# A change to a kernel

A Trainium2 kernel in raw Bass. Each change is traced through the code before it is run; then its result is given, and at the end why.

## The inputs

From the reference program:

~~~python
D_MODEL = 2048
BATCH = 1
SEQ = 128
DEPTH = 1
DEC_BATCH = 1
DEC_SEQ = 256
PAST_LEN = 128
GRID_W = 64
HEAD_DIM = 128
Q_BLOCK = 128
EPS = 1e-6
ROPE_THETA = 10000.0
DA_HEADS = 4
DA_DH = HEAD_DIM // 2
LRU_WIDTH = 512
LRU_BLOCKS = 4
LRU_BS = LRU_WIDTH // LRU_BLOCKS
LRU_C = 8.0
CONV_W = 4
CONV_LEFT = 2
NA_HEADS = 4
NA_ROWS = 8
NA_COLS = 16
GQA_Q_HEADS = 4
GQA_KV_HEADS = 2
IN_SPLITS = (DA_HEADS * HEAD_DIM, DA_HEADS * HEAD_DIM, DA_HEADS * HEAD_DIM,
             LRU_WIDTH, LRU_WIDTH,
             NA_HEADS * HEAD_DIM, NA_HEADS * HEAD_DIM, NA_HEADS * HEAD_DIM,
             GQA_Q_HEADS * HEAD_DIM, GQA_KV_HEADS * HEAD_DIM, GQA_KV_HEADS * HEAD_DIM)
IN_WIDTH = sum(IN_SPLITS)
MIX_WIDTH = DA_HEADS * HEAD_DIM + LRU_WIDTH + NA_HEADS * HEAD_DIM + GQA_Q_HEADS * HEAD_DIM
FFN_HIDDEN = ((8 * D_MODEL // 3 + 255) // 256) * 256
kernel_name = "hybrid_diffusion_parallel_heads_step"
~~~

The reference program's inputs, by name, type and shape:

~~~text
x_prompt: float32 [1, 128, 2048]
x_sample: float32 [1, 256, 2048]
cache_diff_kv: float32 [1, 1, 2, 128, 4, 128]
state_rglru: float32 [1, 1, 2, 512]
cache_na_kv: float32 [1, 1, 2, 128, 4, 128]
cache_gqa_kv: float32 [1, 1, 2, 128, 2, 128]
c: float32 [1, 2048]
c_ctx: float32 [2048]
w_mod: float32 [1, 2048, 12288]
b_mod: float32 [1, 12288]
norm_g: float32 [1, 4, 2048]
w_in: float32 [1, 2048, 5120]
diff_lambda_w: float32 [1, 4, 64]
lru_conv_w: float32 [1, 4, 512]
lru_conv_b: float32 [1, 512]
lru_gate_w: float32 [1, 2, 2, 4, 128, 128]
lru_gate_b: float32 [1, 2, 2, 512]
lru_lambda: float32 [1, 2, 512]
na_rpb: float32 [1, 4, 15, 31]
gqa_qk_g: float32 [1, 2, 128]
w_out: float32 [1, 2048, 2048]
w_ffn_in: float32 [1, 2048, 11264]
w_ffn_out: float32 [1, 5632, 2048]
~~~

## The kernel

This version passes the check below. Parts that the changes do not touch are left out, as marked.

~~~python
from contextlib import ExitStack
import numpy as np
import concourse.bass as bass
from concourse import mybir
F32 = mybir.dt.float32
F32R = mybir.dt.float32r
ALU = mybir.AluOpType
ACT = mybir.ActivationFunctionType
AX_X = mybir.AxisListType.X
P = 128
D = 2048
CTX, LAT = 128, 256
TB = (CTX + LAT) // P
T = CTX + LAT
KD = D // P
NC = 512
KG = 4
HD = 128
IN_W = 5120
IN_N = IN_W // NC
FFN = 5632
FFN_N = FFN // NC
FK = FFN // P
# ... lines 24 to 26 left out
GRID_W = 64
BX, DQ, BG, DK, DV, AQ, AK, AV, CQ, CK, CV = 0, 512, 1024, 1536, 1792, 2048, 2560, 3072, 3584, 4096, 4608
IN_BLOCKS = [3, 8, 4, 9, 0, 1, 2, 5, 6, 7]
RAW = 6
RING = 2
HK = KG // 2
KH = KD // 2
KG2 = FK // KG
EARLY = 4
IN_STEPS = IN_N * KG
# ... lines 37 to 43 stand in the diff
    if s < IN_STEPS:
        return ("in",) + in_step(s)
    if s < STEPS:
# ... lines 47 to 65 stand in the diff
N_TILES = len(PLAN)
TILE = {key: t for t, key in enumerate(PLAN)}
GEMM_NO, MOD_NO = {}, {}
# ... lines 69 to 75 stand in the diff
UNITS = [(kind, h, tb) for kind, h in HEADS for tb in range(TB)]
NU = len(UNITS)
# ... lines 78 to 85 left out
    for hd, (kind, h) in enumerate(HEADS):
# ... lines 87 to 90 left out
        for tb in range(TB):
# ... lines 92 to 115 left out
K_SLOT = [0, 0, 1, 1] + [hd % 2 for hd in range(4, 12)]
# ... lines 117 to 119 left out
NA_OFF = 3
NA_RHO = 7
PADW = 48 + 31 + 48
# ... lines 123 to 128 stand in the diff
    RW0 = X0 + TB * D * 4
    HI0 = RW0 + RAW * KG * NC * 4
    H0 = HI0 + RING * KG * NC * 4
    U0 = H0 + 2 * KD * T * 4
    P0 = U0 + FK * T * 4
    def at(name, shape, off, dt=F32):
        return nc.alloc_sbuf_tensor_at(name, shape, dt, offset=base + off)
    x_sb = at("x_sb", [P, TB, D], X0)
    xT = at("xT", [P, KD, T], X0)
# ... lines 138 to 156 left out
    raw = at("raw", [P, RAW, KG, NC], RW0)
    whi = at("whi", [P, 2 * RING, HK * NC], HI0, F32R)
    wlo = at("wlo", [P, 2 * RAW, HK * NC], RW0, F32R)
    h_hi = at("h_hi", [P, KD, T], H0, F32R)
    h_lo = at("h_lo", [P, KD, T], H0 + KD * T * 4, F32R)
    j_hi = [at(f"j_hi{s}", [P, KG, T], H0 + s * 12288, F32R) for s in range(2)]
    j_lo = [at(f"j_lo{s}", [P, KG, T], H0 + s * 12288 + 6144, F32R) for s in range(2)]
    y2 = at("y2", [P, TB, D], H0 + KD * T * 4)
    ppad = at("ppad", [GRID_W, 4 * NA_RHO, PADW], H0 + 34816)
    sq = at("sq", [P, KD, T], U0)
    xnT = at("xnT", [P, KD, T], U0 + 12288)
    ysq = at("ysq", [P, 4 * TB, NC], U0 + 12288)
# ... lines 169 to 174 stand in the diff
    rows2 = at("rows2", [P, P], U0 + 57856)
    silu = at("silu", [P, 2, 2, KD], U0 + 58368)
    U = at("U", [P, IN_N, TB, NC], U0)
    pool_t = at("pool_t", [P, 768], U0 + 61440)
    gw = at("gw", [P, 4, P], U0 + 64512)
# ... lines 180 to 185 stand in the diff
    pc2 = at("pc2", [P, P], P0 + 1536)
    modc = at("modc", [P, 96, 2], P0 + 2048)
    stat = at("stat", [P, 2 * KD + 30], P0 + 2816)
    modrow = at("modrow", [P, NC], P0 + 3072)
    diag = at("diag", [P, KG, P], P0 + 3072)
# ... lines 191 to 198 left out
    hb, sp4 = small("hb", 16), small("sp4", 8)
# ... lines 200 to 204 left out
    spt = small("spt", 32)
    NG, CW, CB, GB, LL, ST = 0, 64, 80, 84, 100, 108
    with ExitStack() as ctx:
        ps = [ctx.enter_context(nc.psum_tensor(f"ps{b}", [P, NC], F32)) for b in range(8)]
        sem = lambda name: ctx.enter_context(nc.semaphore(name))
        raw_in = [sem(f"raw_in{s}") for s in range(RAW)]
        w_hi, w_lo, w_used, m_used = sem("w_hi"), sem("w_lo"), sem("w_used"), sem("m_used")
        par_in, par2_in, x_in, tab_in = sem("par_in"), sem("par2_in"), sem("x_in"), sem("tab_in")
        xp_zero = sem("xp_zero")
        sp_a, sp_e = sem("sp_a"), sem("sp_e")
        par_t, par_cp = sem("par_t"), sem("par_cp")
# ... lines 216 to 222 stand in the diff
        l_setup, gw_in = sem("l_setup"), sem("gw_in")
        l_tr, l_xp, l_xc = sem("l_tr"), sem("l_xp"), sem("l_xc")
        l_gate, l_tanh, l_q, l_a, l_tq = sem("l_gate"), sem("l_tanh"), sem("l_q"), sem("l_a"), sem("l_tq")
        l_s, l_mu = sem("l_s"), sem("l_mu")
        l_g1, l_g2, l_gg, l_y = sem("l_g1"), sem("l_g2"), sem("l_gg"), sem("l_y")
        dch, pch = sem("dch"), sem("pch")
# ... lines 229 to 234 left out
        t_ps, t_cp, pv_ps, o_ev = sem("t_ps"), sem("t_cp"), sem("pv_ps"), sem("o_ev")
        rc_ok, ss_ok, ra_ok, oa_sc = sem("rc_ok"), sem("ss_ok"), sem("ra_ok"), sem("oa_sc")
        cv_ps, cv_hi, cv_lo = sem("cv_ps"), sem("cv_hi"), sem("cv_lo")
        dg_ok, g_ps, y_part, y_add, y_cp, y_g = (sem(n) for n in ("dg_ok", "g_ps", "y_part", "y_add", "y_cp", "y_g"))
        y_sq, o_ps, x1_ok, x1_in = sem("y_sq"), sem("o_ps"), sem("x1_ok"), sem("x1_in")
        out_st, gate_ok = sem("out_st"), sem("gate_ok")
# ... lines 241 to 246 stand in the diff
            return U[:, col // NC, tb, col % NC:col % NC + w]
        def u3(col, w):
            return U[:, col // NC, :, col % NC:col % NC + w]
# ... lines 250 to 273 left out
        def used(*key):
            return 2 * GEMM_NO[TILE[key]] + 2
# ... lines 276 to 286 left out
        def xt_bank(k):
            return 3 + k % 5
        @block.sync
        def _(sp):
            sp.dma_start(rows1[0:16, :], c.rearrange("a (k p) -> (a k) p", p=P)).then_inc(par_in, 16)
            sp.dma_start(rows1[16:32, :], c_ctx.rearrange("(k p) -> k p", p=P)).then_inc(par_in, 16)
            sp.dma_start(rows1[32:128, :], b_mod.rearrange("a (k p) -> (a k) p", p=P)).then_inc(par_in, 16)
            sp.dma_start(ident[:, :], ident_d).then_inc(par_in, 16)
            for t in range(N_TILES):
# ... lines 296 to 301 stand in the diff
                    i = GATES_AT[PLAN[t]]
                    if i:
                        sp.wait_ge(l_gate, 4 * i)
                    sp.dma_start(gw[:, :, :], gate_w.rearrange("a d g n c e -> (a n) c (d g) e")[i]).then_inc(gw_in, 16)
                sp.dma_start(raw[:, t % RAW].rearrange("p k n -> p (k n)"), wst[t]).then_inc(raw_in[t % RAW], 16)
            for tb in range(TB):
                for b in range(2):
                    part = slice(D // 2 * b, D // 2 * (b + 1))
                    sp.wait_ge(fin, 2 * tb + b + 1)
                    sp.dma_start(y_p[0, :, part] if tb == 0 else y_s[0, (tb - 1) * P:tb * P, part], x_sb[:, tb, part]).then_inc(out_st, 16)
# ... lines 312 to 322 stand in the diff
                                         ACT.Copy).then_inc(w_hi, 1)
# ... lines 324 to 343 left out
            for src in (norm_g.rearrange("a j (k p) -> (a j k) p", p=P),
# ... lines 345 to 349 left out
                act.dma_start(rows2[row:row + src.shape[0], :], src).then_inc(par2_in, 16)
                row += src.shape[0]
            act.wait_ge(par_t, 1)
            nc.scalar.activation(pc1[:, :], ps[4][:, 0:128], ACT.Copy).then_inc(par_cp, 1)
# ... lines 354 to 359 stand in the diff
            nc.scalar.activation(spt[:, 8:16], spt[:, 0:8], ACT.Exp, scale=-1.0).then_inc(sp_e, 1)
            act.wait_ge(x_in, 16)
            for q in range(4):
                nc.scalar.activation(sq[:, KG * q:KG * q + KG, :], xT[:, KG * q:KG * q + KG, :], ACT.Square).then_inc(sq_done, 1)
            def h_high(ks, done, src):
# ... lines 365 to 374 stand in the diff
                if i:
                    act.wait_ge(l_gg, i)
                nc.scalar.activation(XP[:, 2:2 + CTX], ps[4][:, 0:CTX], ACT.Copy)
                nc.scalar.activation(XP[:, 2 + L0:2 + L0 + LAT], ps[4][:, CTX:T], ACT.Copy)
                nc.scalar.activation(BGT[:, 0:T], ps[5][:, 0:T], ACT.Copy).then_inc(l_xp, 1)
# ... lines 380 to 384 left out
            def lru_gates(i):
                for g in range(4):
                    d, kind = g % 2, g // 2
                    act.wait_ge(l_gate, i * 4 + g + 1)
                    nc.scalar.activation((RT, II)[kind][d][:, 0:LW], ps[4 + g][:, 0:LW], ACT.Tanh,
                                         bias=hb[:, i + 8 * d + 4 * kind:i + 8 * d + 4 * kind + 1],
# ... lines 391 to 489 left out
            for s in range(STEPS):
                i, phase = (s - EARLY * KG) // 3, (s - EARLY * KG) % 3
                lru = 0 <= i < 4
                m, kgs = mod_tiles(s)
# ... lines 494 to 497 left out
                hi(*step_key(s + 1))
                if s == EARLY * KG:
                    act.wait_ge(l_setup, 2)
# ... lines 501 to 507 stand in the diff
                    lru_gates(i)
# ... lines 509 to 525 left out
            def y_out(y, n, last):
                act.wait_ge(w_used, last)
                for tb in range(TB):
                    b = ps[3 * (n % 2) + tb]
                    nc.scalar.activation(y[:, tb, n * NC:(n + 1) * NC], b[:, :], ACT.Copy).then_inc(y_cp, 1)
                    ins = nc.scalar.activation(b[:, :], b[:, :], ACT.Square, scale=D ** -0.5,
                                               accum_out=yss[:, 4 * tb + n:4 * tb + n + 1])
                ins.then_inc(y_done, 1)
            gap(STEPS - 1, 2)
            for tb in range(TB):
                for b in range(2):
                    act.wait_ge(x1_ok, 2 * tb + b + 1)
# ... lines 538 to 548 stand in the diff
            for n in range(4):
                for q in range(KG2):
                    hi("down", n, q)
                    v = n * KG2 + q
# ... lines 553 to 559 stand in the diff
                    if q == 1 and n:
                        y_out(y2, n - 1, used("down", n - 1, KG2 - 1))
            act.wait_ge(w_used, used("down", 3, 1))
            act.wait_ge(g_ps, 16)
            for j in range(2):
                nc.scalar.activation(gate_sb[:, j, :], ps[7 - j][:, :], ACT.Copy).then_inc(gate_ok, 1)
            for tb in range(TB):
                act.wait_ge(o_ps, tb + 1)
                nc.scalar.activation(ysd[:, tb, :], ps[3 + tb][:, :], ACT.Square, scale=D ** -0.5,
                                     accum_out=yss[:, 4 * tb + 3:4 * tb + 4]).then_inc(y_sq, 1)
        @block.tensor
        def _(pe):
            def halves(t):
                g = GEMM_NO[t]
                for b in range(2):
                    pe.wait_ge(w_lo, 2 * g + b + 1)
                    yield b, whi[:, 2 * (g % RING) + b], wlo[:, 2 * (t % RAW) + b]
# ... lines 577 to 618 left out
            def bank_freed(s, tb):
# ... lines 620 to 634 left out
                else:
                    pe.wait_ge(y_add, TB * (s - IN_STEPS - OUT_N - 1) + tb + 1)
            def rows_ready(s, k):
                if s < IN_STEPS:
                    pe.wait_ge(h_ls, k + 1)
                elif s < IN_STEPS + OUT_N:
# ... lines 641 to 648 stand in the diff
                for tb in range(TB):
                    bank_freed(s, tb)
                    xs = slice(tb * P, (tb + 1) * P)
                    acc = ps[in_bank(s, tb)][:, :]
                    for b, wh, wl in parts:
                        for kk in range(HK):
                            k = KG * kg + HK * b + kk
                            cols = slice(kk * NC, (kk + 1) * NC)
# ... lines 657 to 686 left out
            nc.tensor.matmul(ps[0][:, 0:T], ones[:, :], sq[:, 0, :], start=True, stop=True).then_inc(ms_ps, 1)
            mod_turn(0)
            for kg in range(KG):
# ... lines 690 to 699 stand in the diff
                    for e in (13, 15):
# ... lines 701 to 776 left out
            def turn_back(kind, h):
                c = CONV_NO[kind, h]
                if c:
                    pe.wait_ge(cv_lo, c)
                if kind == "D":
                    pe.wait_ge(o_ev, TB * (h + 1))
                elif kind == "A":
                    pe.wait_ge(oa_sc, TB * (h + 1))
                else:
# ... lines 786 to 793 stand in the diff
            def gain_bank(idx):
                return (4 + 2 * (idx // 2 % 2) + idx % 2) if idx < 8 else 7 - idx % 2
            def gains(idx):
                pe.wait_ge(dg_ok, idx + 1)
# ... lines 798 to 801 left out
                elif idx < 8:
# ... lines 803 to 809 stand in the diff
                    if what == "V":
                        values(n)
                    elif what == "P":
# ... lines 813 to 815 left out
                    elif what == "Q":
                        queries_turn(n)
                    else:
# ... lines 819 to 825 stand in the diff
                if g >= TB * (STEPS - OUT_N) and g % TB < 2:
# ... lines 827 to 836 stand in the diff
                    lru_turn(i)
# ... lines 838 to 841 left out
            pe.wait_ge(xn_done, 4 + TB)
            for k in range(5):
                x_transpose(k)
            def up(k, bank, w, xs, first, last):
# ... lines 846 to 850 left out
            first = [list(halves(TILE[("up", 0, part)])) for part in range(2)]
# ... lines 852 to 861 left out
            for f in range(1, FK):
                for part in range(2):
                    if f >= 4 and part == 0:
                        pe.wait_ge(h3_ok, f - 3)
                    for b, wh, wl in halves(TILE[("up", f, part)]):
                        for k in range(KH * b, KH * b + KH):
                            ins = up_k(k, 2 * (f % 4) + part, wh, wl)
                        ins.then_inc(w_used, 1)
            for n in range(4):
                if n >= 2:
                    pe.wait_ge(y_done, n - 1)
# ... lines 873 to 880 stand in the diff
                    rows_tile(("down", n, q), q, 3 * (n % 2), j_hi[v % 2], j_lo[v % 2], FK - 1)
# ... lines 882 to 884 left out
        def _(dve):
            count = [0]
            def link(ins):
                count[0] += 1
# ... lines 889 to 898 stand in the diff
            dve.wait_ge(silu_t, 1)
# ... lines 900 to 922 stand in the diff
            link(V.tensor_tensor(sq[:, 0:4, :], sq[:, 0:4, :], sq[:, 8:12, :], ALU.add))
# ... lines 924 to 932 left out
            for tb in range(TB):
# ... lines 934 to 942 stand in the diff
                link(V.tensor_reduce(modc[:, k0:k0 + 4, :], ps[mod_bank(m)][:, :].rearrange("p (f j c) -> p f c j", f=4, j=KG)[:, :, 0:2, :],
                                     AX_X, ALU.add))
                V.tensor_tensor(modc[:, k0:k0 + 4, :], modc[:, k0:k0 + 4, :],
                                pc1[:, 32 + k0:36 + k0].unsqueeze(2).to_broadcast([P, 4, 2]), ALU.add).then_inc(mod_col, 1)
            def gain(k0, j, one, ks=range(KD)):
                a, n = ks[0], len(ks)
                g = pc2[:, NG + KD * j + a:NG + KD * j + a + n].unsqueeze(2).to_broadcast([P, n, 2])
                m = modc[:, k0 + a:k0 + a + n, :]
                if one:
# ... lines 952 to 984 stand in the diff
                    if tb < TB - 1:
                        dve.wait_ge(acc_ps, 2 * ENDS[s] + tb + 1)
                    else:
                        dve.wait_ge(w_used, used("in", n, kg))
# ... lines 989 to 1091 left out
            def gap(s, tb):
# ... lines 1093 to 1109 left out
                if g in CONV:
                    kind, h = CONV[g]
                    dve.wait_ge(cv_hi, CONV_NO[kind, h] + 1)
# ... lines 1113 to 1122 stand in the diff
                for tb in range(TB):
                    dve.wait_ge(y_cp, 3 * n + tb + 1)
                    V.tensor_tensor(y[:, tb, n * NC:(n + 1) * NC], y[:, tb, n * NC:(n + 1) * NC],
                                    ps[7 if tb == 0 else 6][:, :], ALU.mult).then_inc(y_g, 1)
            def y1_gate(n, tb):
# ... lines 1128 to 1134 stand in the diff
                m, kgs = mod_tiles(s)
# ... lines 1136 to 1141 stand in the diff
                        y1_gate(n - 1, tb)
                if lru and phase == 0:
# ... lines 1144 to 1157 stand in the diff
                    lru_decay(i)
                if lru and phase == 2:
                    lru_scan(i)
                if s in (IN_STEPS - 2, IN_STEPS - 1):
                    for b in range(2 * (s % 2), 2 * (s % 2) + 2):
                        dve.wait_ge(mb_hi, b + 1)
                        V.tensor_tensor(h_lo[:, 4 + b, :].rearrange("p (t f) -> p t f", f=P), u3(BX + b * P, P),
# ... lines 1165 to 1174 stand in the diff
                    diagonal(G_M, n + 1, 1, 2 * n + 2)
            dve.wait_ge(x1_in, 32)
# ... lines 1177 to 1185 left out
            def norm_diagonal(tb):
# ... lines 1187 to 1189 left out
                V.tensor_scalar(diag[:, tb, :], ident[:, :], xrs[:, tb:tb + 1], None, ALU.mult).then_inc(xn_done, 1)
# ... lines 1191 to 1193 left out
            norm_diagonal(0)
            residual(2)
# ... lines 1196 to 1202 stand in the diff
                dve.wait_ge(s_tanh, f + 1)
# ... lines 1204 to 1219 stand in the diff
                        diagonal(G_F, n, 1 if q == 3 else 0, 8 + 2 * n + (q == 6))
            dve.wait_ge(gate_ok, 2)
            dve.wait_ge(y_g, 21)
            for tb in range(TB):
                dve.wait_ge(y_sq, 12 + tb + 1)
                V.tensor_tensor(y2[:, tb, 3 * NC:], ps[3 + tb][:, :], gate_sb[:, 0 if tb == 0 else 1, :], ALU.mult).then_inc(y_g, 1)
# ... lines 1226 to 1232 left out
        def _(pool):
            G = nc.gpsimd
            count = [0]
            def link(ins):
                count[0] += 1
                ins.then_inc(pch, 1)
                pool.wait_ge(pch, count[0])
# ... lines 1240 to 1244 left out
            G.memset(stat[:, 2 * KD:], 0.0).then_inc(stat_z, 1)
            link(G.memset(ppad[:, :, :], 0.0))
            for h in range(4):
                src = bass.AP(tensor=na_rpb.tensor, offset=(h * 15 + 4) * 31, ap=[[0, GRID_W], [31, NA_RHO], [1, 31]])
# ... lines 1249 to 1254 stand in the diff
            G.memset(XP[:, :], 0.0).then_inc(xp_zero, 1)
            pool.dma_start(tables[:, :], tables_d).then_inc(tab_in, 16)
            pool.dma_start(gbc[:, :, :].rearrange("p j d -> p (j d)"),
                           bass.AP(tensor=qk_g.tensor, offset=0, ap=[[0, P], [1, 2 * HD]])).then_inc(tab_in, 16)
# ... lines 1259 to 1261 left out
            def halves(v, left):
                n = v.shape[-1]
                while n > left:
                    n //= 2
                    link(G.tensor_tensor(v[:, :, 0:n], v[:, :, 0:n], v[:, :, n:2 * n], ALU.add))
# ... lines 1267 to 1373 left out
            for tb in range(TB):
                r = xrs[:, tb:tb + 1]
                pool.wait_ge(sq_done, 4 + 2 * tb + 1)
                link(G.tensor_scalar(r, xsh[:, 2 * tb:2 * tb + 1], 1.0, EPS, ALU.mult, ALU.add))
# ... lines 1378 to 1383 stand in the diff
                pool.wait_ge(y_sq, 12 + tb + 1)
# ... lines 1385 to 1390 left out
def weight_tiles(w_mod, w_in, w_out, w_ffn_in, w_ffn_out):
# ... lines 1392 to 1394 left out
    def chunk(w, n):
        return w[:, P * n:P * (n + 1)].reshape(KD, P, P).transpose(1, 0, 2).reshape(P, KD * P)
    out = np.empty((N_TILES, P, KG * NC), w_mod.dtype)
# ... lines 1398 to 1403 stand in the diff
            out[t] = rows(w_out, a, b)
        elif kind == "up":
            out[t] = chunk(w_ffn_in, FK + a if b == 0 else a)
# ... lines 1407 to 1441 left out
~~~

## The check

Each version is built for the chip and then run in the instruction-level simulator with its race detector on. The run must end, and the outputs must be finite and agree with the reference within bounds. A version can fail by a data race, a semaphore race, a deadlock, NaN or inf, wrong values, a read of memory that it has not written, or a refusal by the build. The simulator fills memory that was never written with NaN and refuses most reads of bytes that still belong to an earlier tile.

## Change 1, to the kernel above

~~~diff
--- before.py
+++ after.py
@@ -37,7 +37,8 @@
 OUT_N = D // NC
 OUT_KG = [1, 3, 0, 2]
 STEPS = IN_STEPS + OUT_N * KG
-MOD_ORDER = [4, 0, 5, 1, 6, 2, 7, 3] + list(range(8, 24))
+MOD_ORDER = [4, 0, 5, 1, 6, 2, 7, 3] + list(range(8, 20))
+GATE_F = 4
 def in_step(s):
     return (s % EARLY, s // EARLY) if s < EARLY * KG else (s // KG, s % KG)
 def step_key(s):
@@ -47,19 +48,19 @@
         return ("out", s % OUT_N, OUT_KG[(s - IN_STEPS) // OUT_N])
     return ("up", 0, 0)
 def mod_tiles(s):
-    if s < IN_STEPS:
-        m, first = 2 + s // 2, s % 2 * 2
-        return m, [] if s == 0 else [0, 1, 2, 3] if s == 1 else [first, first + 1]
-    if s - IN_STEPS in (2, 3, 4, 5):
-        m, first = 22 + (s - IN_STEPS - 2) // 2, s % 2 * 2
-        return m, [first, first + 1]
-    return 0, []
+    m, first = 2 + s // 2, s % 2 * 2
+    if s == 0 or m >= len(MOD_ORDER):
+        return 0, []
+    return m, [0, 1, 2, 3] if s == 1 else [first, first + 1]
 def tile_plan():
     plan = [("mod", m, kg) for m in range(2) for kg in range(KG)]
     for s in range(STEPS):
         m, kgs = mod_tiles(s)
         plan += [("mod", m, kg) for kg in kgs] + [step_key(s)]
-    plan += [("up", f, part) for f in range(FK) for part in range(2)]
+    for f in range(FK):
+        plan += [("up", f, part) for part in range(2)]
+        if GATE_F <= f < GATE_F + KD:
+            plan.append(("gate", f - GATE_F, 0))
     plan += [("down", n, q) for n in range(D // NC) for q in range(KG2)]
     return plan
 PLAN = tile_plan()
@@ -69,7 +70,7 @@
 for _t, _key in enumerate(PLAN):
     if _key[0] == "mod":
         MOD_NO[_t] = len(MOD_NO)
-    else:
+    elif _key[0] != "gate":
         GEMM_NO[_t] = len(GEMM_NO)
 SH_M, SC_M, G_M, SH_F, SC_F, G_F = (KD * j for j in range(6))
 HEADS = [("D", h) for h in range(4)] + [("A", h) for h in range(4)] + [("C", h) for h in range(4)]
@@ -123,6 +124,7 @@
 def build(nc, wst, xt_d, x_p, x_s, cdiff, state, cna, cgqa, c, c_ctx, b_mod, norm_g, lam_w, conv_w,
           conv_b, gate_w, gate_b, lru_lam, na_rpb, qk_g, ident_d, tables_d,
           y_p, y_s, o_diff, o_state, o_na, o_gqa):
+    silu_d = nc.dram_tensor("silu_rows", (2 * KD, P), F32, kind="Internal").ap()
     rpb_pad = nc.dram_tensor("rpb_pad", (GRID_W, 4 * NA_RHO * PADW), F32, kind="Internal").ap()
     base = (nc.sbuf_base + 31) // 32 * 32
     X0 = 0
@@ -169,6 +171,7 @@
     dump = at("dump", [P, 2 * TB, D // 2], H0)
     ysd = at("ysd", [P, TB, NC], U0)
     gate_sb = at("gate_sb", [P, 2, NC], U0 + 8192)
+    diag_b = at("diag_b", [P, KG, P], U0 + 43008)
     dg3 = at("dg3", [P, TB, P], U0 + 2 * TB * D * 4)
     dsel = at("dsel", [P, TB, P], U0 + 2 * TB * D * 4 + 1536)
     rows1 = at("rows1", [P, P], U0 + 57344)
@@ -180,6 +183,9 @@
     y1 = [at(f"y1_{n}", [P, TB, NC], off) for n, off in enumerate((U0, U0 + 61440, U0 + 6144, U0 + 36864))]
     y1p = y1[0:3] + [at("y1p_3", [P, TB, NC], X0 + 16384)]
     h3T = at("h3T", [P, FK, T], U0)
+    srow = at("srow", [2 * KD, P], U0 + 58880)
+    sbc = at("sbc", [P, 2, D], U0 + 51200)
+    product = at("product", [P, D], U0 + 43008)
     ident = at("ident", [P, P], P0)
     ones = at("ones", [P, P], P0 + 512)
     pc1 = at("pc1", [P, P], P0 + 1024)
@@ -216,7 +222,7 @@
         silu_t, stat_ok = sem("silu_t"), sem("stat_ok")
         sq_done, rs_done, xn_done = sem("sq_done"), sem("rs_done"), sem("xn_done")
         sq_sum, ms_ps, ms_ok, dg3_ok, rb_ps = sem("sq_sum"), sem("ms_ps"), sem("ms_ok"), sem("dg3_ok"), sem("rb_ps")
-        xt_ps = sem("xt_ps")
+        xt_ps, xs_ok = sem("xt_ps"), sem("xs_ok")
         h_f, h_hs, h_ls = sem("h_f"), sem("h_hs"), sem("h_ls")
         stat_z, mod_row, mod_tr = sem("stat_z"), sem("mod_row"), sem("mod_tr")
         mod_col, acc_ps, part_a, part_d, u_done, y_done = (sem(n) for n in ("mod_col", "acc_ps", "part_a", "part_d", "u_done", "y_done"))
@@ -241,6 +247,7 @@
         s_tanh, s_silu, h3_ok = sem("s_tanh"), sem("s_silu"), sem("h3_ok")
         jh, jl = sem("jh"), sem("jl")
         fin = sem("fin")
+        srow_t, srow_ok, srow_w, sbc_in, dot_ok = (sem(n) for n in ("srow_t", "srow_ok", "srow_w", "sbc_in", "dot_ok"))
         stored = sem("stored")
         block = ctx.enter_context(nc.Block())
         def u1(tb, col, w):
@@ -296,6 +303,8 @@
                 if t >= RAW:
                     if t - RAW in GEMM_NO:
                         sp.wait_ge(w_used, 2 * GEMM_NO[t - RAW] + 2)
+                    elif PLAN[t - RAW][0] == "gate":
+                        sp.wait_ge(dot_ok, 2 * PLAN[t - RAW][1] + 2)
                     else:
                         sp.wait_ge(m_used, MOD_NO[t - RAW] + 1)
                 if PLAN[t] in GATES_AT:
@@ -312,11 +321,11 @@
             sp.wait_ge(out_st, 2 * TB * 16)
         @block.scalar
         def _(act):
-            def hi(*key):
+            def hi(*key, bs=(0, 1)):
                 t = TILE[key]
                 g = GEMM_NO[t]
                 act.wait_ge(raw_in[t % RAW], 16 * (t // RAW + 1))
-                for b in range(2):
+                for b in bs:
                     if g >= RING:
                         act.wait_ge(w_used, 2 * (g - RING) + b + 1)
                     nc.scalar.activation(whi[:, 2 * (g % RING) + b], raw[:, t % RAW, HK * b:HK * b + HK].rearrange("p k n -> p (k n)"),
@@ -354,6 +363,8 @@
             act.wait_ge(par_cp, 1)
             nc.scalar.activation(silu[:, 0].rearrange("p j k -> p (j k)"), pc1[:, 0:32], ACT.Tanh,
                                  scale=0.5).then_inc(silu_t, 1)
+            act.wait_ge(par_in, 64)
+            nc.scalar.activation(srow[:, :], rows1[0:2 * KD, :], ACT.Tanh, scale=0.5).then_inc(srow_t, 1)
             act.wait_ge(par_t, 2)
             nc.scalar.activation(pc2[:, 0:116], ps[5][:, 0:116], ACT.Copy).then_inc(par_cp, 1)
             act.wait_ge(sp_a, 1)
@@ -365,10 +376,18 @@
                 for k in ks:
                     act.wait_ge(h_f, done + k + 1)
                     nc.scalar.activation(h_hi[:, k, :], src[:, k, :], ACT.Copy).then_inc(h_hs, 1)
+            def h_shift(g):
+                act.wait_ge(xs_ok, g + 1)
+                act.wait_ge(mod_col, 2 * g + 2)
+                for k in range(KG * g, KG * g + KG):
+                    nc.scalar.activation(h_hi[:, k, 0:CTX], xT[:, k, 0:CTX], ACT.Identity, bias=modc[:, SH_M + k, 1:2])
+                    nc.scalar.activation(h_hi[:, k, CTX:T], xT[:, k, CTX:T], ACT.Identity,
+                                         bias=modc[:, SH_M + k, 0:1]).then_inc(h_hs, 1)
             rows_out(0)
             rows_out(1)
-            hi("in", *in_step(0))
-            h_high(range(0, 4), 0, xT)
+            hi("in", *in_step(0), bs=(0,))
+            h_shift(0)
+            hi("in", *in_step(0), bs=(1,))
             def lru_in(i):
                 act.wait_ge(l_tr, i + 1)
                 act.wait_ge(xp_zero, 1)
@@ -501,7 +520,7 @@
                 if s < EARLY:
                     part_out(s)
                 if s % 4 == 3 and s < 12:
-                    h_high(range(s + 1, s + 5), 0, xT)
+                    h_shift(s // 4 + 1)
                 if lru and phase == 0:
                     lru_in(i)
                 if lru and phase == 1:
@@ -538,11 +557,13 @@
                     nc.scalar.activation(dump[:, 2 * tb + b, :], x_sb[:, tb, D // 2 * b:D // 2 * (b + 1)], ACT.Square,
                                          scale=D ** -0.5, accum_out=xsh[:, 2 * tb + b:2 * tb + b + 1]).then_inc(sq_done, 1)
             hi("up", 0, 1)
-            h_high(range(KD), KD, xnT)
+            h_high(range(KD), 0, xnT)
             for f in range(FK):
                 if f + 1 < FK:
                     hi("up", f + 1, 0)
                 act.wait_ge(w_used, used("up", f, 0))
+                if f == 28:
+                    act.wait_ge(dot_ok, 2 * KD)
                 nc.scalar.activation(h3T[:, f, :], ps[2 * (f % 4)][:, 0:T], ACT.Tanh, scale=0.5).then_inc(s_tanh, 1)
                 if f + 1 < FK:
                     hi("up", f + 1, 1)
@@ -553,7 +574,7 @@
                     if n == 0:
                         act.wait_ge(h3_ok, KG * q + KG)
                     if v < 2:
-                        act.wait_ge(w_used, used("up", FK - 1, 1))
+                        act.wait_ge(w_used, used("up", FK - 1, 1) - 1 + v)
                     else:
                         act.wait_ge(w_used, used("down", (v - 2) // KG2, (v - 2) % KG2))
                     nc.scalar.activation(j_hi[v % 2][:, :, :], h3T[:, KG * q:KG * q + KG, :], ACT.Copy).then_inc(jh, 1)
@@ -641,8 +662,27 @@
                     pe.wait_ge(mb_lo, k - 3)
                 else:
                     pe.wait_ge(cv_lo, {3: 4, 0: 8, 2: 12}[k // KG])
+            def first_tile():
+                for b, wh, wl in halves(TILE[step_key(0)]):
+                    for tb in range(TB):
+                        xs = slice(tb * P, (tb + 1) * P)
+                        for kk in range(HK):
+                            k = HK * b + kk
+                            cols = slice(kk * NC, (kk + 1) * NC)
+                            if tb == 0:
+                                pe.wait_ge(h_ls, k + 1)
+                            nc.tensor.matmul(ps[tb][:, :], h_hi[:, k, xs], wh[:, cols], start=(k == 0), stop=False)
+                            nc.tensor.matmul(ps[tb][:, :], h_lo[:, k, xs], wh[:, cols], start=False, stop=False)
+                            ins = nc.tensor.matmul(ps[tb][:, :], h_hi[:, k, xs], wl[:, cols], start=False, stop=(k == KG - 1))
+                        if tb == TB - 1:
+                            ins.then_inc(w_used, 1)
+                        elif b:
+                            ins.then_inc(acc_ps, 1)
             def step_tile(s, mid, gap):
                 kg = step_key(s)[2]
+                if s == 0:
+                    first_tile()
+                    return
                 parts = list(halves(TILE[step_key(s)]))
                 alone = s < EARLY * KG or s >= IN_STEPS
                 first, last = alone or kg == 0, alone or kg == KG - 1
@@ -690,10 +730,9 @@
                 mod_tile(1, kg)
                 if kg == 0:
                     pe.wait_ge(dg3_ok, 1)
-                    nc.tensor.matmul(ps[1][:, 0:T], ones[:, :], dg3[:, :, :].rearrange("p t n -> p (t n)"),
+                    nc.tensor.matmul(ps[6][:, 0:T], ones[:, :], dg3[:, :, :].rearrange("p t n -> p (t n)"),
                                      start=True, stop=True).then_inc(rb_ps, 1)
             mod_turn(1)
-            pe.wait_ge(xn_done, 4)
             pe.wait_ge(par_cp, 2)
             def lru_turn(i):
                 if i == 0:
@@ -786,8 +825,6 @@
                     pe.wait_ge(o_ev, C0 + TB * (h + 1))
                 if (kind, h) == ("D", 0):
                     pe.wait_ge(st_cp, 1)
-                if (kind, h) == ("A", 0):
-                    pe.wait_ge(mod_col, 24)
                 for tb in range(TB):
                     ins = nc.tensor.transpose(ps[3][:, tb * P:(tb + 1) * P], u1(tb, QCOL[kind] + h * HD, HD), ident[:, :])
                 ins.then_inc(cv_ps, 1)
@@ -803,7 +840,8 @@
                     pe.wait_ge(y_g, 3 * (n - 1))
                 else:
                     pe.wait_ge(y_g, 3 * n)
-                nc.tensor.matmul(ps[gain_bank(idx)][:, :], ones[:, :], diag[:, :, :].rearrange("p f n -> p (f n)"),
+                src = diag_b if idx < 8 and idx % 2 else diag
+                nc.tensor.matmul(ps[gain_bank(idx)][:, :], ones[:, :], src[:, :, :].rearrange("p f n -> p (f n)"),
                                  start=True, stop=True).then_inc(g_ps, 1)
             def gap(g):
                 for what, n in GAPS[g]:
@@ -819,7 +857,7 @@
                         scores(n)
                 if g == TB * IN_STEPS - 1:
                     pe.wait_ge(l_y, 4)
-                    pe.wait_ge(mod_col, 22)
+                    pe.wait_ge(mod_col, 20)
                     nc.tensor.transpose(ps[3][0:8, 0:P], stc[:, :], ident[:, :]).then_inc(st_t, 1)
                 if g in CONV:
                     turn_back(*CONV[g])
@@ -827,10 +865,10 @@
                     gains(2 * (g // TB - STEPS + OUT_N) + g % TB)
             for s in range(STEPS):
                 m, kgs = mod_tiles(s)
-                if m >= 22 and kgs and kgs[0] == 0:
-                    pe.wait_ge(cv_lo, 4)
                 for kg in kgs:
                     mod_tile(m, kg)
+                if s == 1:
+                    pe.wait_ge(xn_done, 4)
                 step_tile(s, m if KG - 1 in kgs else None, gap)
                 i, phase = (s - EARLY * KG + 1) // 3, (s - EARLY * KG + 1) % 3
                 if 0 <= i < 4 and phase == 0:
@@ -873,8 +911,8 @@
                 for q in range(KG2):
                     v = n * KG2 + q
                     pe.wait_ge(jl, v + 1)
-                    if v == 0:
-                        pe.wait_ge(h3_ok, FK)
+                    if v < 2:
+                        pe.wait_ge(h3_ok, FK - 2 + 2 * v)
                     if v == 4 * KG2 - 1:
                         last_tile(("down", n, q), q, 3 * (n % 2), j_hi[v % 2], j_lo[v % 2], FK - 1)
                         break
@@ -889,10 +927,10 @@
                 ins.then_inc(dch, 1)
                 dve.wait_ge(dch, count[0])
             V = nc.vector
-            def lo(*key):
+            def lo(*key, bs=(0, 1)):
                 t = TILE[key]
                 g = GEMM_NO[t]
-                for b in range(2):
+                for b in bs:
                     dve.wait_ge(w_hi, 2 * g + b + 1)
                     V.tensor_tensor(wlo[:, 2 * (t % RAW) + b], raw[:, t % RAW, HK * b:HK * b + HK].rearrange("p k n -> p (k n)"),
                                     whi[:, 2 * (g % RING) + b].bitcast(F32), ALU.subtract).then_inc(w_lo, 1)
@@ -900,23 +938,12 @@
             link(V.scalar_tensor_tensor(silu[:, 1].rearrange("p j k -> p (j k)"), silu[:, 0].rearrange("p j k -> p (j k)"),
                                         1.0, pc1[:, 0:32], ALU.add, ALU.mult))
             V.tensor_scalar(stat[:, 0:2 * KD].rearrange("p (k j) -> p j k", j=2), silu[:, 1], 0.5, None, ALU.mult).then_inc(stat_ok, 1)
+            dve.wait_ge(srow_t, 1)
+            link(V.scalar_tensor_tensor(srow[:, :], srow[:, :], 1.0, rows1[0:2 * KD, :], ALU.add, ALU.mult))
+            V.tensor_scalar(srow[:, :], srow[:, :], 0.5, None, ALU.mult).then_inc(srow_ok, 1)
             dve.wait_ge(par_cp, 2)
             V.tensor_scalar(hb[:, :], pc2[:, GB:GB + 16], 0.5, None, ALU.mult).then_inc(l_setup, 1)
             V.scalar_tensor_tensor(spt[:, 0:8], pc2[:, LL:LL + 8], -1.0, pc2[:, LL:LL + 8], ALU.mult, ALU.max).then_inc(sp_a, 1)
-            dve.wait_ge(sp_e, 1)
-            e8, z8, w8 = spt[:, 8:16], spt[:, 16:24], spt[:, 24:32]
-            link(V.tensor_scalar(z8, e8, 2.0, None, ALU.add))
-            link(V.reciprocal(z8, z8))
-            link(V.tensor_tensor(z8, z8, e8, ALU.mult))
-            link(V.tensor_tensor(w8, z8, z8, ALU.mult))
-            link(V.tensor_scalar(e8, w8, 1.0 / 17, 1.0 / 15, ALU.mult, ALU.add))
-            for m in (13, 11, 9, 7, 5, 3, 1):
-                link(V.tensor_tensor(e8, e8, w8, ALU.mult))
-                link(V.tensor_scalar(e8, e8, 1.0 / m, None, ALU.add))
-            link(V.tensor_tensor(e8, e8, z8, ALU.mult))
-            link(V.tensor_scalar(w8, pc2[:, LL:LL + 8], -1.0, 0.0, ALU.mult, ALU.max))
-            link(V.scalar_tensor_tensor(sp4[:, :], e8, 2.0, w8, ALU.mult, ALU.add))
-            V.tensor_scalar(sp4[:, :], sp4[:, :], 4.0, None, ALU.mult).then_inc(l_setup, 1)
             dve.wait_ge(sq_done, 2)
             link(V.tensor_tensor(sq[:, 0:4, :], sq[:, 0:4, :], sq[:, 4:8, :], ALU.add))
             dve.wait_ge(sq_done, 3)
@@ -934,9 +961,24 @@
                 ins = V.tensor_scalar(dg3[:, tb, :], ident[:, :], xrs[:, tb:tb + 1], None, ALU.mult)
             ins.then_inc(dg3_ok, 1)
             dve.wait_ge(rb_ps, 1)
-            for q in range(4):
+            def softplus():
+                dve.wait_ge(sp_e, 1)
+                e8, z8, w8 = spt[:, 8:16], spt[:, 16:24], spt[:, 24:32]
+                link(V.tensor_scalar(z8, e8, 2.0, None, ALU.add))
+                link(V.reciprocal(z8, z8))
+                link(V.tensor_tensor(z8, z8, e8, ALU.mult))
+                link(V.tensor_tensor(w8, z8, z8, ALU.mult))
+                link(V.tensor_scalar(e8, w8, 1.0 / 17, 1.0 / 15, ALU.mult, ALU.add))
+                for m in (13, 11, 9, 7, 5, 3, 1):
+                    link(V.tensor_tensor(e8, e8, w8, ALU.mult))
+                    link(V.tensor_scalar(e8, e8, 1.0 / m, None, ALU.add))
+                link(V.tensor_tensor(e8, e8, z8, ALU.mult))
+                link(V.tensor_scalar(w8, pc2[:, LL:LL + 8], -1.0, 0.0, ALU.mult, ALU.max))
+                link(V.scalar_tensor_tensor(sp4[:, :], e8, 2.0, w8, ALU.mult, ALU.add))
+                V.tensor_scalar(sp4[:, :], sp4[:, :], 4.0, None, ALU.mult).then_inc(l_setup, 1)
+            def row_scaled(q):
                 V.tensor_tensor(xT[:, KG * q:KG * q + KG, :], xT[:, KG * q:KG * q + KG, :],
-                                ps[1][:, 0:T].unsqueeze(1).to_broadcast([P, KG, T]), ALU.mult).then_inc(xn_done, 1)
+                                ps[6][:, 0:T].unsqueeze(1).to_broadcast([P, KG, T]), ALU.mult).then_inc(xn_done, 1)
             def mod_out(m):
                 k0 = 4 * MOD_ORDER[m]
                 dve.wait_ge(mod_tr, m + 1)
@@ -952,33 +994,52 @@
                     link(V.scalar_tensor_tensor(m, m, 1.0, g, ALU.add, ALU.mult))
                 else:
                     link(V.tensor_tensor(m, m, g, ALU.mult))
-            def modulate(k, done, sc, sh):
-                if done:
-                    dve.wait_ge(xt_ps, k + 1)
-                src, dst = (ps[xt_bank(k)], xnT) if done else (xT[:, k], xT)
-                V.tensor_scalar(dst[:, k, 0:CTX], src[:, 0:CTX], modc[:, sc + k, 1:2], modc[:, sh + k, 1:2],
+            def modulate(k):
+                dve.wait_ge(xt_ps, k + 1)
+                src = ps[xt_bank(k)]
+                V.tensor_scalar(xnT[:, k, 0:CTX], src[:, 0:CTX], modc[:, SC_F + k, 1:2], modc[:, SH_F + k, 1:2],
                                 ALU.mult, ALU.add)
-                V.tensor_scalar(dst[:, k, CTX:T], src[:, CTX:T], modc[:, sc + k, 0:1], modc[:, sh + k, 0:1],
+                V.tensor_scalar(xnT[:, k, CTX:T], src[:, CTX:T], modc[:, SC_F + k, 0:1], modc[:, SH_F + k, 0:1],
                                 ALU.mult, ALU.add).then_inc(h_f, 1)
-            def h_low(k, done):
-                dve.wait_ge(h_hs, done + k + 1)
-                V.tensor_tensor(h_lo[:, k, :], (xnT if done else xT)[:, k, :], h_hi[:, k, :].bitcast(F32), ALU.subtract).then_inc(h_ls, 1)
-            def mod_and_split(ks, done, sc, sh):
-                for k in ks:
-                    modulate(k, done, sc, sh)
-                    if k > ks[0]:
-                        h_low(k - 1, done)
-                h_low(ks[-1], done)
+            def h_low(k):
+                dve.wait_ge(h_hs, KD + k + 1)
+                V.tensor_tensor(h_lo[:, k, :], xnT[:, k, :], h_hi[:, k, :].bitcast(F32), ALU.subtract).then_inc(h_ls, 1)
+            def mod_and_split():
+                for k in range(KD):
+                    modulate(k)
+                    if k:
+                        h_low(k - 1)
+                h_low(KD - 1)
+            def col_scaled(g):
+                ks = slice(KG * g, KG * g + KG)
+                dve.wait_ge(mod_col, 2 * g + 1)
+                gain(SC_M, 0, True, range(KG * g, KG * g + KG))
+                dve.wait_ge(xn_done, g + 1)
+                V.tensor_tensor(xT[:, ks, 0:CTX], xT[:, ks, 0:CTX],
+                                modc[:, SC_M + KG * g:SC_M + KG * g + KG, 1:2].to_broadcast([P, KG, CTX]), ALU.mult)
+                V.tensor_tensor(xT[:, ks, CTX:T], xT[:, ks, CTX:T],
+                                modc[:, SC_M + KG * g:SC_M + KG * g + KG, 0:1].to_broadcast([P, KG, LAT]), ALU.mult).then_inc(xs_ok, 1)
             def first_h(g):
-                dve.wait_ge(mod_col, 2 * g + 2)
-                gain(SC_M, 0, True, range(4 * g, 4 * g + 4))
                 if g == 1:
                     dve.wait_ge(rpb_w, 80)
-                mod_and_split(range(4 * g, 4 * g + 4), 0, SC_M, SH_M)
-            dve.wait_ge(xn_done, 4)
+                dve.wait_ge(xs_ok, g + 1)
+                dve.wait_ge(mod_col, 2 * g + 2)
+                for k in range(KG * g, KG * g + KG):
+                    dve.wait_ge(h_hs, k + 1)
+                    V.scalar_tensor_tensor(h_lo[:, k, 0:CTX], xT[:, k, 0:CTX], modc[:, SH_M + k, 1:2],
+                                           h_hi[:, k, 0:CTX].bitcast(F32), ALU.add, ALU.subtract)
+                    V.scalar_tensor_tensor(h_lo[:, k, CTX:T], xT[:, k, CTX:T], modc[:, SH_M + k, 0:1],
+                                           h_hi[:, k, CTX:T].bitcast(F32), ALU.add, ALU.subtract).then_inc(h_ls, 1)
+            row_scaled(0)
             mod_out(0)
+            col_scaled(0)
+            row_scaled(1)
             mod_out(1)
+            lo("in", *in_step(0), bs=(0,))
             first_h(0)
+            lo("in", *in_step(0), bs=(1,))
+            row_scaled(2)
+            row_scaled(3)
             def part_add(s):
                 n, kg = in_step(s)
                 for tb in range(TB):
@@ -1113,10 +1174,13 @@
                     k = KBASE[kind] + h
                     V.tensor_tensor(h_lo[:, k, :], ps[3][:, 0:T], h_hi[:, k, :].bitcast(F32), ALU.subtract).then_inc(cv_lo, 1)
             def diagonal(g0, n, cond, idx):
-                if idx:
+                if idx >= 8:
                     dve.wait_ge(g_ps, idx)
+                elif idx >= 2:
+                    dve.wait_ge(g_ps, idx - 1)
+                dst = diag_b if idx < 8 and idx % 2 else diag
                 for f in range(4):
-                    ins = V.tensor_scalar(diag[:, f, :], ident[:, :], modc[:, g0 + 4 * n + f, cond:cond + 1], None, ALU.mult)
+                    ins = V.tensor_scalar(dst[:, f, :], ident[:, :], modc[:, g0 + 4 * n + f, cond:cond + 1], None, ALU.mult)
                 ins.then_inc(dg_ok, 1)
             def y_gate(y, n, idx):
                 dve.wait_ge(g_ps, idx + 2)
@@ -1128,7 +1192,6 @@
                 dve.wait_ge(g_ps, 2 * n + (1 if tb == 0 else 2))
                 dve.wait_ge(y_sq, TB * n + tb + 1)
                 V.tensor_tensor(y1[n][:, tb, :], y1[n][:, tb, :], ps[4 + 2 * (n % 2) + (tb > 0)][:, :], ALU.mult).then_inc(y_g, 1)
-            lo("in", *in_step(0))
             for s in range(STEPS):
                 i, phase = (s - EARLY * KG) // 3, (s - EARLY * KG) % 3
                 lru = 0 <= i < 4
@@ -1136,6 +1199,8 @@
                 n = s - (STEPS - OUT_N)
                 if s > EARLY * KG:
                     gap(s - 1, 2)
+                if n >= 0:
+                    diagonal(G_M, n, 0, 2 * n + 1)
                 lo(*step_key(s + 1))
                 if n > 0:
                     for tb in range(TB):
@@ -1144,14 +1209,16 @@
                     lru_conv(i)
                 if KG - 1 in kgs and s < EARLY * KG:
                     mod_out(m)
+                    if m < 8 and m % 2 == 0:
+                        col_scaled(m // 2)
+                if s == 2:
+                    softplus()
                 if s % 4 == 3 and s < 12:
                     first_h(s // 4 + 1)
                 if EARLY <= s < EARLY * KG:
                     part_add(s)
                 if s >= EARLY * KG:
                     gap(s, 0)
-                    if n >= 0:
-                        diagonal(G_M, n, 0, 2 * n + 1)
                     if KG - 1 in kgs:
                         mod_out(m)
                 if lru and phase == 1:
@@ -1165,10 +1232,9 @@
                                         h_hi[:, 4 + b, :].rearrange("p (t f) -> p t f", f=P).bitcast(F32),
                                         ALU.subtract).then_inc(mb_lo, 1)
                 if s == IN_STEPS + 7:
-                    dve.wait_ge(mod_col, 24)
+                    dve.wait_ge(mod_col, 20)
                     gain(G_M, 1, False)
                     gain(SC_F, 2, True)
-                    gain(G_F, 3, False)
                 if s >= EARLY * KG:
                     gap(s, 1)
                 if -1 <= n < OUT_N - 1:
@@ -1196,7 +1262,23 @@
             norm_diagonal(1)
             norm_diagonal(2)
             lo("up", 0, 1)
-            mod_and_split(range(KD), KD, SC_F, SH_F)
+            mod_and_split()
+            def j_low(v):
+                q = v % KG2
+                dve.wait_ge(jh, v + 1)
+                V.tensor_tensor(j_lo[v % 2][:, :, :], h3T[:, KG * q:KG * q + KG, :], j_hi[v % 2][:, :, :].bitcast(F32),
+                                ALU.subtract).then_inc(jl, 1)
+            def gate_dots(j):
+                t = TILE[("gate", j, 0)]
+                w = raw[:, t % RAW].rearrange("p k n -> p (k n)")
+                if j == 0:
+                    dve.wait_ge(sbc_in, 16)
+                else:
+                    dve.wait_ge(dot_ok, 2 * j)
+                dve.wait_ge(raw_in[t % RAW], 16 * (t // RAW + 1))
+                for c, dst in ((0, product[:, :]), (1, w)):
+                    V.scalar_tensor_tensor(dst, w, 1.0, sbc[:, c, :], ALU.mult, ALU.mult,
+                                           accum_out=modc[:, G_F + j, c:c + 1]).then_inc(dot_ok, 1)
             for f in range(FK):
                 if f + 1 < FK:
                     lo("up", f + 1, 0)
@@ -1204,16 +1286,25 @@
                 V.scalar_tensor_tensor(h3T[:, f, :], h3T[:, f, :], 1.0, ps[2 * (f % 4)][:, 0:T], ALU.add, ALU.mult).then_inc(s_silu, 1)
                 if f + 1 < FK:
                     lo("up", f + 1, 1)
+                if f == FK - 1:
+                    lo("down", 0, 0)
+                    j_low(0)
                 dve.wait_ge(w_used, used("up", f, 1))
                 dve.wait_ge(s_silu, f + 1)
                 V.scalar_tensor_tensor(h3T[:, f, :], h3T[:, f, :], 0.5, ps[2 * (f % 4) + 1][:, 0:T], ALU.mult, ALU.mult).then_inc(h3_ok, 1)
+                if GATE_F <= f < GATE_F + KD:
+                    gate_dots(f - GATE_F)
+                if f == GATE_F + KD:
+                    dve.wait_ge(dot_ok, 2 * KD)
+                    link(V.tensor_tensor(modc[:, G_F:G_F + KD, :], modc[:, G_F:G_F + KD, :],
+                                         pc1[:, 32 + G_F:32 + G_F + KD].unsqueeze(2).to_broadcast([P, KD, 2]), ALU.add))
+                    gain(G_F, 3, False)
             for n in range(4):
                 for q in range(KG2):
                     v = n * KG2 + q
-                    lo("down", n, q)
-                    dve.wait_ge(jh, v + 1)
-                    V.tensor_tensor(j_lo[v % 2][:, :, :], h3T[:, KG * q:KG * q + KG, :], j_hi[v % 2][:, :, :].bitcast(F32),
-                                    ALU.subtract).then_inc(jl, 1)
+                    if v:
+                        lo("down", n, q)
+                        j_low(v)
                     if q == 1 and n:
                         y_gate(y2, n - 1, 8 + 2 * (n - 1))
                     if q in (3, 6):
@@ -1249,6 +1340,8 @@
                 pool.dma_start(ppad[:, NA_RHO * h:NA_RHO * (h + 1), 48:79], src).then_inc(rpb_w, 16)
             pool.wait_ge(rpb_w, 64)
             pool.dma_start(rpb_pad, ppad[:, :, :].rearrange("p r w -> p (r w)")).then_inc(rpb_w, 16)
+            pool.wait_ge(srow_ok, 1)
+            pool.dma_start(silu_d, srow[:, :]).then_inc(srow_w, 16)
             pool.wait_ge(ms_ok, 1)
             inv_rms(xrs[:, :], xss[:, :], 3, D).then_inc(rs_done, 1)
             pool.wait_ge(h_ls, KD)
@@ -1378,6 +1471,10 @@
                 pool.wait_ge(sq_done, 4 + 2 * tb + 2)
                 link(G.tensor_tensor(r, r, xsh[:, 2 * tb + 1:2 * tb + 2], ALU.add))
                 G.tensor_tensor(r, r, negh[:, 0:1], ALU.pow).then_inc(rs_done, 1)
+            pool.wait_ge(srow_w, 16)
+            pool.wait_ge(h_ls, 2 * KD)
+            pool.dma_start(sbc[:, :, :].rearrange("p j k -> p (j k)"),
+                           bass.AP(tensor=silu_d.tensor, offset=0, ap=[[0, P], [1, 2 * D]])).then_inc(sbc_in, 16)
             pool.wait_ge(rs_done, 7)
             row_means(y_done, 3)
             for tb in range(TB):
@@ -1398,6 +1495,8 @@
     for t, (kind, a, b) in enumerate(PLAN):
         if kind == "mod":
             out[t] = rows(w_mod, MOD_ORDER[a], b)
+        elif kind == "gate":
+            out[t] = w_mod[:, P * (G_F + a):P * (G_F + a + 1)].T
         elif kind == "in":
             out[t] = rows(w_in, IN_BLOCKS[a], b)
         elif kind == "out":
~~~

### Trace

1. The diff, hunk by hunk.
- Plan: `MOD_ORDER` has 20 entries. `mod_tiles` stops at m=19. Sixteen "gate" tiles follow up f=4..19.
- Buffers: DRAM `silu_d`; SBUF `diag_b`, `srow`, `sbc`, `product`. Semaphores: `xs_ok`, `srow_t`, `srow_ok`, `srow_w`, `sbc_in`, `dot_ok`.
- SP: a wait on `dot_ok` for slots left by gate tiles.
- ScalarE: split `hi`, `srow` tanh, `h_shift`, a wait at f=28, an earlier `j_hi`.
- TensorE: `first_tile`, row scale in `ps[6]`, moved `xn_done` wait, `diag_b` source, earlier down start.
- VectorE: split `lo`, `srow` silu, later `softplus`, `row_scaled`, `col_scaled`, new `first_h`, double diagonal, `gate_dots`, early `j_low(0)`.
- Pool: DMA `srow` to `silu_d`, later DMA `silu_d` to `sbc`. Host: gate tiles.

2. Modulation coverage. m=2+s//2<20 gives s<36, so mods 0..19 produce columns 0..79, which are SH_M to SC_F. G_F is 80..95, from gates j=0..15. `mod_col` ends at 20, and the waits now name 20. `G_M` is gained at s=47, after that count. The counts agree.

3. Gate tiles and raw slots. In the region the plan is up, up, gate, period 3 with RAW=6, so the tenant before gate j+2 is gate j. SP waits `dot_ok` 2j+2 there, and VectorE reaches it after `h3_ok` of f=4+j without needing tile j+2. Tile 0 waits on a GEMM's `w_used`. In-place output into `w` comes with c=1, the second dot; the slot is refilled after both. `product` is rewritten only after `dot_ok` 2j. No cycle and no early refill.

4. Gate arithmetic. The host tile is `w_mod[:, P*(G_F+a):...].T`: partition is output column, free is k. `silu_d` rows 0..15 are c, 16..31 c_ctx, so `sbc[:,0]` is c and `sbc[:,1]` c_ctx, matching condition indices 0 and 1. The bias is `pc1[:,112:128]`, the last rows of b_mod. Values agree.

5. Late aliasing. `product` spans U0+43008..51200 and `sbc` 51200..67584, which is exactly FK*T*4 = 67584. h3T slice f begins at 1536f; 28*1536=43008. ScalarE waits `dot_ok` 32 at f=28, and all dots are issued by f=19. xnT ends at 36864 and the `sbc` load also waits `h_ls` 32. Both ends close.

6. Startup: can ScalarE and VectorE block each other? VectorE does `row_scaled(0)`, `mod_out(0)`, `col_scaled(0)` (mod_col 1, xn_done 1, then xs_ok 1), `row_scaled(1)`, `mod_out(1)`, then `lo` half 0. ScalarE does `hi` half 0 first, then `h_shift(0)` on xs_ok 1 and mod_col 2. `first_h(0)` follows h_hs 1..4. TensorE waits `w_lo` 1 and `h_ls` k+1. At s=3, `h_shift(1)` wants xs_ok 2 (after m=2 at s=1) and mod_col 4 (m=3 at s=3). For g=3, m=6 ends at s=9 and m=7 at s=11. It drains.

7. `ps[6]` is read by `row_scaled(2)` and `(3)` after the first tile. The first tile uses banks 0..2. TensorE waits `xn_done` 4 at s=1, after mod tile 2. `mod_bank` and the mod row bank stand in left-out lines, so no fault can be charged here.

8. Diagonals. idx 2..7 waits g_ps idx-1, so matmul idx-2, which read the same buffer, has finished. idx 8 waits 8. `diag_b` at 43008 lies in U block 7 (7*6144=43008), which holds CQ. It is first written at s=52, after `gap(51,2)`. TensorE needs cv_lo 12 for kg=2 at s=52 before it can run that step's gaps, so all twelve conversions precede this point on VectorE, each behind `cv_hi`. The block-7 reads are over.

9. Down start. `j_hi[0]` and `j_lo[0]` cover h_hi k=0..7, freed by the first half of up 43; `w_used` minus 1 says that. v=1 waits for the full count. h3_ok 42 frees f≤41, so banks 0..2 are clear. `j_low(0)` follows `h3_ok` of 4 and jh. It holds.

10. `srow`: [32, 128] fp32 at U0+58880, bytes 58880..59392 on partitions 0..31. Its writes close: ScalarE after par_in 64, VectorE after srow_t, `srow_ok` on the last. The reader is
`pool.dma_start(silu_d, srow[:, :]).then_inc(srow_w, 16)`.
Who overwrites these bytes afterwards? U block 9 starts at 55296; its tb=1 rows fill 57344..59392, so they cover all of `srow`. `IN_BLOCKS` is [3, 8, 4, 9, ...], so block 9 belongs to in-step n=3, first computed at s=3. `part_out(s)` runs on ScalarE for s<4. Its body is left out, but block 9 (CV) must be filled long before the FFN.

11. Is the DMA's read finished before that write? `srow_w` is a new name, so the diff shows every use: the increment and `pool.wait_ge(srow_w, 16)`. That wait stands after the `x_sb` statistics, when the block has long been written and used. `rs_done` from Pool shows only that the DMA was issued. `rpb_w` 80 in `first_h(1)` covers the earlier rpb DMA alone. Pool issues the table DMAs later, but the Trainium skill's DMA page says DMAs on one queue are not ordered in completion and only the full semaphore count says that data has landed. Nothing on the ScalarE or VectorE path to block 9 takes `srow_w`. The neighbouring case shows the contrast: `ppad`, read by the rpb DMA, is guarded by `rpb_w` 80 before h_lo overwrites it.

12. The suspicion therefore stays open: the read of `srow` by DMA and the write of U block 9, tb=1, on partitions 0..31 are unordered. By time the DMA should be long done, so values would likely come out right, but a detector going by semaphores has no edge. Everything else printed closes, apart from the unseen bank map of step 7. The forecast is a data race, met around the first write of block 9.

Verdict before the run: it fails with a data race (chance of passing: 14 in 100).

### Result

The version passed the check. It also gave the right result on a Trainium2 chip.

## Why change 1 passed

A near version deadlocked:

~~~text
DeadlockException: Deadlock detected!
simulate(): machine quiescent with 67 timeline(s) still parked — deadlock:
  core 0 I-14073: parked on SemWait { wait: SyncWait { sync_type: semaphore, id: 132, ant_name: Some("h_hs"), wait_mode: sem_ge_imm, wait_value: Some(17), wait_reg: None }, receive_overhead_ns: 7 }
  core 0 I-15413: parked on SemWait { wait: SyncWait { sync_type: semaphore, id: 142, ant_name: Some("y_done"), wait_mode: sem_ge_imm, wait_value: Some(3), wait_reg: None }, receive_overhead_ns: 35 }
[cut]
~~~

From that version to this one:

~~~diff
--- before.py
+++ after.py
@@ -558,5 +558,5 @@
                                          scale=D ** -0.5, accum_out=xsh[:, 2 * tb + b:2 * tb + b + 1]).then_inc(sq_done, 1)
             hi("up", 0, 1)
-            h_high(range(KD), KD, xnT)
+            h_high(range(KD), 0, xnT)
             for f in range(FK):
                 if f + 1 < FK:
@@ -1472,4 +1472,8 @@
                 link(G.tensor_tensor(r, r, xsh[:, 2 * tb + 1:2 * tb + 2], ALU.add))
                 G.tensor_tensor(r, r, negh[:, 0:1], ALU.pow).then_inc(rs_done, 1)
+            pool.wait_ge(srow_w, 16)
+            pool.wait_ge(h_ls, 2 * KD)
+            pool.dma_start(sbc[:, :, :].rearrange("p j k -> p (j k)"),
+                           bass.AP(tensor=silu_d.tensor, offset=0, ap=[[0, P], [1, 2 * D]])).then_inc(sbc_in, 16)
             pool.wait_ge(rs_done, 7)
             row_means(y_done, 3)
~~~

The tightest place is the count on `h_f`. The old first-half `modulate` raised it 16 times. The change replaces that path with `col_scaled`, `h_shift` and the new `first_h`, which raise `xs_ok`, `h_hs` and `h_ls`, never `h_f`. Only the 16 second-half `modulate(k)` calls still raise it, so its printed total is 16. `h_high(range(KD), 0, xnT)` waits for 1 to 16.

The near version kept `KD`, so ScalarE waited for `h_f` 17. VectorE ran `modulate(0)`, `modulate(1)`, then parked in `h_low(0)` at `KD + k + 1` = 17 on `h_hs`, the value in the message. `h_hs` keeps its offset, because `h_shift` still gives it 16. The ScalarE wait is likely among the parked timelines cut from the message. The parked `y_done` 3 fits Pool in `row_means(y_done, 3)`.

The near version also lacked the only `sbc_in` increment, so `gate_dots(0)` would have hung next (not run separately). Here Pool waits `srow_w` 16 and `h_ls` 32, then loads `sbc`. The rule is from the code: a wait must not exceed the increments left. This version also ran correctly on the chip.

The trace in hindsight. Step 10 went wrong: "block 9 belongs to in-step n=3". `IN_BLOCKS` picks the weight columns (`rows(w_in, IN_BLOCKS[a], b)`). U goes by the kernel's own columns: DK and DV, 1536 and 1792, are in U block 3, and weight block 9 is the GQA K and V of `IN_SPLITS`. U block 9 is CV, the last step group, s=36..39, as step 8's reading of CQ in block 7 already implied.

Step 11 then used only half of the DMA page. The page also says that a later completed descriptor shows an earlier one on that queue of the same SDMA engine has finished reading, and that a semaphore increment follows every earlier write of its SDMA engine. The `tab_in` DMAs follow the `srow` DMA on Pool, so a full `tab_in` count likely supplies the order. It was assumed that only `srow_w` could.

Step 6 counted `h_hs` and `h_ls` but no step counted `h_f`, the place the near version broke.

To carry over. When a change replaces a block that incremented a shared semaphore, recount the remaining increments against every later wait's offset. Before claiming a race over reused bytes, derive the buffer's block index from the column constants, not from the weight permutation.
